# Extra matmuls with discarded results in the attention phase's tensor-engine prologue

A Trainium2 kernel in raw Bass, reviewed for correctness before it was run.

## The reference

~~~python
import jax, jax.numpy as jnp
from jax import lax
import numpy as np
D_MODEL = 1024
BATCH = 1
SEQ = 2048
DEPTH = 1
CHUNK = 64
N_META = 16
HEAD_DIM = 64
A_HEADS = 8
A_KV_HEADS = 2
A_WINDOW = 128
A_WINDOW_CHUNKS = A_WINDOW // CHUNK
B_HEADS = 8
B_KV_RANK = 128
IDX_HEADS = 8
IDX_DIM = 64
TOPK_MAX = 256
B_Q_BLOCK = 64
D_FF = -(-8 * D_MODEL // (3 * 256)) * 256
DEEPNORM_ALPHA = (2 * DEPTH) ** 0.25
DEEPNORM_BETA = (8 * DEPTH) ** -0.25
A_Q = A_HEADS * HEAD_DIM
A_KV = A_KV_HEADS * HEAD_DIM
B_Q = B_HEADS * HEAD_DIM
IN_COLS = (A_Q, A_KV, A_KV, B_Q, B_KV_RANK, IDX_HEADS * IDX_DIM, IDX_DIM, IDX_HEADS, 2 * D_MODEL)
IN_WIDTH = sum(IN_COLS)
kernel_name = "hybrid_swa_sink_dsa_gated_deepnorm"
def layer_norm(x, g, b, eps=1e-5):
    xf = x.astype(jnp.float32)
    mu = jnp.mean(xf, axis=-1, keepdims=True)
    xc = xf - mu
    var = jnp.mean(xc * xc, axis=-1, keepdims=True)
    return (xc * lax.rsqrt(var + eps) * g.astype(jnp.float32) + b.astype(jnp.float32)).astype(x.dtype)
def rms_norm(x, g, eps=1e-6):
    xf = x.astype(jnp.float32)
    ms = jnp.mean(xf * xf, axis=-1, keepdims=True)
    return (xf * lax.rsqrt(ms + eps) * g.astype(jnp.float32)).astype(x.dtype)
def alibi_slopes(n):
    return 2.0 ** (-8.0 * jnp.arange(1, n + 1, dtype=jnp.float32) / n)
def chunk_index(pos):
    return jnp.where(pos < N_META, 0, 1 + (pos - N_META) // CHUNK)
def softmax_with_sink(logits, sink):
    sink_col = jnp.broadcast_to(sink, logits.shape[:-1] + (1,))
    p = jax.nn.softmax(jnp.concatenate([logits, sink_col], axis=-1), axis=-1)
    return p[..., :-1]
def swa_sink_attention(q, k, v, sinks):
    B, L, _ = q.shape
    S = L - N_META
    NC = S // CHUNK
    G = A_HEADS // A_KV_HEADS
    WC = A_WINDOW_CHUNKS * CHUNK
    q = q.reshape(B, L, A_KV_HEADS, G, HEAD_DIM) * (HEAD_DIM ** -0.5)
    k = k.reshape(B, L, A_KV_HEADS, HEAD_DIM)
    v = v.reshape(B, L, A_KV_HEADS, HEAD_DIM)
    slopes = alibi_slopes(A_HEADS).reshape(A_KV_HEADS, G)
    sink = sinks.astype(jnp.float32).reshape(A_KV_HEADS, G)[:, :, None, None]
    qm, km, vm = q[:, :N_META], k[:, :N_META], v[:, :N_META]
    pm = jnp.arange(N_META)
    dist_mm = jnp.abs(pm[:, None] - pm[None, :]).astype(jnp.float32)
    s_mm = jnp.einsum('bqkgd,bskd->bkgqs', qm, km).astype(jnp.float32) - slopes[:, :, None, None] * dist_mm
    p_mm = softmax_with_sink(s_mm, sink).astype(v.dtype)
    o_m = jnp.einsum('bkgqs,bskd->bqkgd', p_mm, vm).reshape(B, N_META, A_Q)
    qr = q[:, N_META:].reshape(B, NC, CHUNK, A_KV_HEADS, G, HEAD_DIM)
    kr = k[:, N_META:].reshape(B, NC, CHUNK, A_KV_HEADS, HEAD_DIM)
    vr = v[:, N_META:].reshape(B, NC, CHUNK, A_KV_HEADS, HEAD_DIM)
    def band(t):
        pad = ((0, 0), (A_WINDOW_CHUNKS - 1, 0), (0, 0), (0, 0), (0, 0))
        tp = jnp.pad(t, pad)
        parts = [tp[:, A_WINDOW_CHUNKS - 1 - w: A_WINDOW_CHUNKS - 1 - w + NC] for w in range(A_WINDOW_CHUNKS - 1, -1, -1)]
        return jnp.concatenate(parts, axis=2)
    kb, vb = band(kr), band(vr)
    c_ids = jnp.arange(NC)
    q_off = jnp.arange(CHUNK)
    j_off = jnp.arange(WC)
    m_ids = jnp.arange(N_META)
    dist_meta = (N_META + c_ids[:, None, None] * CHUNK + q_off[None, :, None] - m_ids[None, None, :]).astype(jnp.float32)
    dist_band = jnp.abs((A_WINDOW_CHUNKS - 1) * CHUNK + q_off[:, None] - j_off[None, :]).astype(jnp.float32)
    band_valid = (c_ids[:, None] - (A_WINDOW_CHUNKS - 1) + j_off[None, :] // CHUNK) >= 0
    s_meta = jnp.einsum('bcqkgd,bmkd->bckgqm', qr, km).astype(jnp.float32)
    s_meta = s_meta - slopes[None, :, :, None, None] * dist_meta[:, None, None]
    s_band = jnp.einsum('bcqkgd,bcskd->bckgqs', qr, kb).astype(jnp.float32)
    s_band = s_band - slopes[:, :, None, None] * dist_band
    s_band = jnp.where(band_valid[:, None, None, None, :], s_band, -jnp.inf)
    p = softmax_with_sink(jnp.concatenate([s_meta, s_band], axis=-1), sink).astype(v.dtype)
    o_r = (jnp.einsum('bckgqm,bmkd->bcqkgd', p[..., :N_META], vm)
           + jnp.einsum('bckgqs,bcskd->bcqkgd', p[..., N_META:], vb)).reshape(B, S, A_Q)
    return jnp.concatenate([o_m, o_r], axis=1)
def dsa_mla_attention(q, c_kv, q_idx, k_idx, w_idx, w_uk, w_uv, topk):
    B, L, _ = q.shape
    n_blk = -(-L // B_Q_BLOCK)
    L_pad = n_blk * B_Q_BLOCK
    q_pos = jnp.arange(L_pad)
    q_chunk = chunk_index(q_pos)
    k_chunk = chunk_index(jnp.arange(L))
    slopes = alibi_slopes(B_HEADS)
    k_idx32 = k_idx.astype(jnp.float32)
    def to_blocks(t):
        t = jnp.pad(t, [(0, 0), (0, L_pad - L)] + [(0, 0)] * (t.ndim - 2))
        return jnp.moveaxis(t.reshape((B, n_blk, B_Q_BLOCK) + t.shape[2:]), 1, 0)
    xs = (to_blocks(q.reshape(B, L, B_HEADS, HEAD_DIM)),
          to_blocks(q_idx.reshape(B, L, IDX_HEADS, IDX_DIM)),
          to_blocks(w_idx),
          q_pos.reshape(n_blk, B_Q_BLOCK),
          q_chunk.reshape(n_blk, B_Q_BLOCK))
    def block(args):
        qb, qib, wb, tpos, tchunk = args
        visible = k_chunk[None, :] <= tchunk[:, None]
        rel = jax.nn.relu(jnp.einsum('bqhd,bsd->bqhs', qib.astype(jnp.float32), k_idx32))
        score = jnp.einsum('bqh,bqhs->bqs', wb.astype(jnp.float32), rel)
        score = jnp.where(visible[None], score, -jnp.inf)
        top_val, top_idx = lax.top_k(score, topk)
        valid = top_val > -jnp.inf
        c_sel = jax.vmap(lambda c, i: c[i])(c_kv, top_idx)
        q_lat = jnp.einsum('bqhd,hrd->bqhr', qb, w_uk)
        logits = jnp.einsum('bqhr,bqkr->bhqk', q_lat, c_sel).astype(jnp.float32) * (HEAD_DIM ** -0.5)
        dist = jnp.abs(tpos[None, :, None] - top_idx).astype(jnp.float32)
        logits = logits - slopes[None, :, None, None] * dist[:, None]
        logits = jnp.where(valid[:, None], logits, -jnp.inf)
        p = jax.nn.softmax(logits, axis=-1).astype(c_sel.dtype)
        ctx = jnp.einsum('bhqk,bqkr->bqhr', p, c_sel)
        o = jnp.einsum('bqhr,hrd->bqhd', ctx, w_uv)
        return o.reshape(B, B_Q_BLOCK, B_Q)
    out = lax.map(block, xs)
    return jnp.moveaxis(out, 0, 1).reshape(B, L_pad, B_Q)[:, :L]
def hybrid_layer(h, w_in, b_gate, kv_norm_g, w_uk, w_uv, k_idx_g, k_idx_b, sinks, w_o_a, w_o_b, w_out,
                 ln1_g, ln1_b, w_ff_gate, w_ff_up, w_ff_down, ln2_g, ln2_b, topk):
    proj = h @ w_in
    split_points = np.cumsum(IN_COLS)[:-1].tolist()
    qa, ka, va, qb, cb, qi, ki, wi, gates = jnp.split(proj, split_points, axis=-1)
    y_a = swa_sink_attention(qa, ka, va, sinks) @ w_o_a
    c_kv = rms_norm(cb, kv_norm_g)
    k_idx = layer_norm(ki, k_idx_g, k_idx_b)
    w_idx = wi * (IDX_HEADS ** -0.5 * IDX_DIM ** -0.5)
    y_b = dsa_mla_attention(qb, c_kv, qi, k_idx, w_idx, w_uk, w_uv, topk) @ w_o_b
    g = jax.nn.sigmoid(gates + b_gate)
    g_a, g_b = g[..., :D_MODEL], g[..., D_MODEL:]
    mix = (g_a * y_a + g_b * y_b) @ w_out
    h = layer_norm(DEEPNORM_ALPHA * h + mix, ln1_g, ln1_b)
    ff = (jax.nn.silu(h @ w_ff_gate) * (h @ w_ff_up)) @ w_ff_down
    return layer_norm(DEEPNORM_ALPHA * h + ff, ln2_g, ln2_b)
def setup_inputs(seed: int = 0) -> dict:
    key = jax.random.key(seed)
    ks = jax.random.split(key, 24)
    def nrm(k, shape, scale):
        return jax.random.normal(k, shape, jnp.float32) * scale
    beta = DEEPNORM_BETA
    return {
        "x": nrm(ks[0], (BATCH, SEQ, D_MODEL), 1.0),
        "meta_tokens": nrm(ks[1], (N_META, D_MODEL), 1.0),
        "ln0_g": 1.0 + nrm(ks[2], (D_MODEL,), 0.02),
        "ln0_b": nrm(ks[3], (D_MODEL,), 0.02),
        "w_in": nrm(ks[4], (DEPTH, D_MODEL, IN_WIDTH), D_MODEL ** -0.5),
        "b_gate": nrm(ks[5], (DEPTH, 2 * D_MODEL), 0.02),
        "kv_norm_g": 1.0 + nrm(ks[6], (DEPTH, B_KV_RANK), 0.02),
        "w_uk": nrm(ks[7], (DEPTH, B_HEADS, B_KV_RANK, HEAD_DIM), B_KV_RANK ** -0.5),
        "w_uv": nrm(ks[8], (DEPTH, B_HEADS, B_KV_RANK, HEAD_DIM), B_KV_RANK ** -0.5),
        "k_idx_g": 1.0 + nrm(ks[9], (DEPTH, IDX_DIM), 0.02),
        "k_idx_b": nrm(ks[10], (DEPTH, IDX_DIM), 0.02),
        "sinks": nrm(ks[11], (DEPTH, A_HEADS), 0.5),
        "w_o_a": nrm(ks[12], (DEPTH, A_Q, D_MODEL), A_Q ** -0.5 * beta),
        "w_o_b": nrm(ks[13], (DEPTH, B_Q, D_MODEL), B_Q ** -0.5 * beta),
        "w_out": nrm(ks[14], (DEPTH, D_MODEL, D_MODEL), D_MODEL ** -0.5 * beta),
        "ln1_g": 1.0 + nrm(ks[15], (DEPTH, D_MODEL), 0.02),
        "ln1_b": nrm(ks[16], (DEPTH, D_MODEL), 0.02),
        "w_ff_gate": nrm(ks[17], (DEPTH, D_MODEL, D_FF), D_MODEL ** -0.5),
        "w_ff_up": nrm(ks[18], (DEPTH, D_MODEL, D_FF), D_MODEL ** -0.5),
        "w_ff_down": nrm(ks[19], (DEPTH, D_FF, D_MODEL), D_FF ** -0.5 * beta),
        "ln2_g": 1.0 + nrm(ks[20], (DEPTH, D_MODEL), 0.02),
        "ln2_b": nrm(ks[21], (DEPTH, D_MODEL), 0.02),
    }
def reference(x, meta_tokens, ln0_g, ln0_b, w_in, b_gate, kv_norm_g, w_uk, w_uv, k_idx_g, k_idx_b, sinks,
              w_o_a, w_o_b, w_out, ln1_g, ln1_b, w_ff_gate, w_ff_up, w_ff_down, ln2_g, ln2_b):
    B, S, D = x.shape
    topk = min(TOPK_MAX, S // 4)
    meta = jnp.broadcast_to(meta_tokens[None].astype(x.dtype), (B, N_META, D))
    h = layer_norm(jnp.concatenate([meta, x], axis=1), ln0_g, ln0_b)
    for l in range(DEPTH):
        h = hybrid_layer(h, w_in[l], b_gate[l], kv_norm_g[l], w_uk[l], w_uv[l], k_idx_g[l], k_idx_b[l], sinks[l],
                         w_o_a[l], w_o_b[l], w_out[l], ln1_g[l], ln1_b[l], w_ff_gate[l], w_ff_up[l], w_ff_down[l],
                         ln2_g[l], ln2_b[l], topk)
    return h[:, N_META:]
_drawn_inputs = setup_inputs
def setup_inputs(seed=0):
    import zlib
    import numpy as np
    out = dict(_drawn_inputs(seed))
    spreads = {}
    factors = {'meta_tokens': 8.0,
     'b_gate': 8.0,
     'kv_norm_g': 8.0,
     'k_idx_g': 5.134,
     'k_idx_b': 6.364,
     'sinks': 8.0,
     'ln1_g': 2.748,
     'ln1_b': 2.729,
     'ln2_g': 2.953,
     'ln2_b': 2.749}
    for name, (base, spread) in spreads.items():
        noise = np.random.default_rng([zlib.crc32(name.encode()), seed]).standard_normal(out[name].shape)
        drawn = base * np.exp(spread * noise) if base else spread * noise
        out[name] = __import__('jax').numpy.asarray(drawn.astype(out[name].dtype))
    for name, factor in factors.items():
        out[name] = (out[name] * factor).astype(out[name].dtype)
    return out
~~~

## The kernel before

This version passed the check below.

Parts that the change does not touch are left out, as marked.

~~~python
from contextlib import ExitStack
import concourse.bass as bass
from concourse import mybir
ALU = mybir.AluOpType
ACT = mybir.ActivationFunctionType
AX = mybir.AxisListType.X
F32 = mybir.dt.float32
F32R = mybir.dt.float32r
I32 = mybir.dt.int32
BF16 = mybir.dt.bfloat16
P = 128
D = 1024
KT = D // P
SEQ = 2048
META = 16
L = SEQ + META
CHUNK = 64
HEADS = 8
DH = 64
TOPK = 256
DFF = 2816
FT = DFF // P
GROUP = 512
NG = SEQ // GROUP
TPG = GROUP // P
ALPHA = 2.0 ** 0.25
PAD = CHUNK
LP = L + PAD
BIG = 1e37
MARK = -3e38
R_QA, R_KA, R_VA, R_QB, R_CB, R_QI, R_KI, R_WI, R_GATE = 0, 512, 640, 768, 1280, 1408, 1920, 1984, 2048
SPLIT_CHUNKS = 16
GATE_COL = 1992
FIRST_CHUNKS, KEY_CHUNKS = [4, 5, 10, 15, 11, 12, 13, 14], 4
WIN = 2 * CHUNK + CHUNK
WA = META + WIN
TINY, TOP = 2.0 ** -126, 3e38
MANTISSA = 23
EXPONENTS = [64, 32, 16, 8, 4, 2, 1]
ROUNDS = len(EXPONENTS) + 1 + MANTISSA
TILES = SEQ // P
STEPS = TILES * HEADS
WH = WA // 2
PT = 4
IDX_AHEAD = 4 * HEADS
LATE = TILES // 2 - 2
LATE_STEPS = {LATE: 37, LATE + 1: 71}
FIRST_STEP, LAST_STEP = -IDX_AHEAD - 7, max(HEADS * (2 * LATE - 2) + 10, STEPS - IDX_AHEAD + 1)
RELOAD_STEPS = 1
WIDEST, RELS = 976, 3
OWN_SEARCHES = 3
PRODUCTS = ["A11", "A12", "S2", "S1", "S3", "A22", "S4"]
DOWN = ["A11", "A12", "S2", "S1", "S3", "S4", "A22"]
CELL, NPASS, RING, LEAD = 4 * GROUP, 2, 4, 3
def f32(ap):
    return ap.bitcast(F32)
class Scope(ExitStack):
# ... lines 58 to 60 left out
    def sb(self, name, shape, dt=F32):
        return self.enter_context(self.nc.sbuf_tensor(f"{self.tag}_{name}", shape, dt))
    def ps(self, name, shape):
        return self.enter_context(self.nc.psum_tensor(f"{self.tag}_{name}", shape, F32))
    def sem(self, name):
        self.all_sems.append(self.enter_context(self.nc.semaphore(f"{self.tag}_{name}")))
# ... lines 67 to 113 left out
OTHERS = [0, 1, 2, 3, 6, 7, 8, 9] + list(range(SPLIT_CHUNKS, 2 * SPLIT_CHUNKS))
UNITS, LOADS = unit_order()
LAST_OF_LOAD = {k: max(u for u, x in enumerate(UNITS) if x[2] == k) for k in range(len(LOADS))}
LAST_OF_GROUP = {g: max(u for u, x in enumerate(UNITS) if x[1] == g) for g in range(NG)}
PIECE_STEPS = piece_steps()
# ... lines 119 to 124 left out
def project_and_select(nc, x, meta_tokens, ln0_g, ln0_b, w_in, b_gate, kv_norm_g, k_idx_g, k_idx_b, h0, proj, v_nat, h_kept, c_kept, dist_kept, late_score, w_uk, wuk_t):
    c_nat_kept, c_hi_kept, c_lo_kept = c_kept
    with Scope(nc, "pj") as s:
# ... lines 128 to 142 left out
        with Scope(nc, "ln") as a:
# ... lines 144 to 155 left out
            half_ln = a.sb("half", [P, 1])
            part = [late_score[0][:, c, D:D + GROUP] for c in range(2)] + [wuk_t[:, :, :].rearrange("p j c -> p (j c)")]
            zeros = part[0]
            turned = [a.ps(f"turned{u}", [P, KT, P]) for u in range(2)]
# ... lines 160 to 169 left out
            TOKENS = [(META + P * i, P, P * i) for i in range(TILES)] + [(0, META, None)]
            NT, NF = len(TOKENS), len(FIRST_CHUNKS)
            SUMS = [(g, c) for g in range(NG) for c in range(NF)] + [(NG, c) for c in range(KEY_CHUNKS)]
# ... lines 173 to 184 left out
            with nc.Block() as block:
# ... lines 186 to 297 left out
                def _(pe):
                    def turn(i):
                        n = TOKENS[i][1]
                        pe.wait_ge(h_ready, i + 1)
# ... lines 302 to 319 left out
                    for i in range(NT):
                        turn(i)
                        for _ in sums_behind(i):
                            sums(done)
# ... lines 324 to 368 left out
        with Scope(nc, "se") as a:
# ... lines 370 to 376 left out
            kb, rstd, neg_scale, undo = a.sb("kb", [P, DH]), a.sb("rstd", [P, 2]), a.sb("neg_scale", [P, HEADS // 2]), a.sb("undo", [P, 2])
            count, wanted, sign = a.sb("count", [P, 2]), a.sb("wanted", [P, 2]), a.sb("sign", [P, 2])
            cg = a.sb("cg", [P, P])
            cin, kin, vin = a.sb("cin", [P, P]), a.sb("kin", [DH, P]), a.sb("vin", [P, P])
# ... lines 381 to 408 left out
            KEY_TILES = [(j, min(P, L - j)) for j in range(0, L, P)]
            NK = len(KEY_TILES)
# ... lines 411 to 438 left out
            with nc.Block() as block:
# ... lines 440 to 523 left out
                def _(pool):
# ... lines 525 to 551 left out
                    def orient(q, c):
                        w = width(2 * q + c)
                        pool.wait_ge(count_ready[c], (ROUNDS + 1) * (q - 1) + 1 if c else q + ROUNDS * handed(q))
                        pool.tensor_scalar(one(sign, c), one(count, c), float(2 * TOPK - w if c else TOPK), 2.0, ALU.is_ge, ALU.mult)
                        pool.memset(one(cand, c), -1.0 if c else 1.0)
                        pool.drain()
# ... lines 558 to 567 left out
                    def judge(q, c, r):
# ... lines 569 to 571 left out
                        if r < len(EXPONENTS):
                            up, down = 2.0 ** EXPONENTS[r], 2.0 ** -EXPONENTS[r]
                            pool.tensor_scalar(one(step, c), one(count, c), one(wanted, c), up - down, ALU.is_ge, ALU.mult)
                            pool.drain()
                            pool.tensor_scalar(one(cand, c), one(step, c), down, one(cand, c), ALU.add, ALU.mult).then_inc(cand_ready[c], 1)
                        elif r == len(EXPONENTS):
                            pool.tensor_scalar(one(step, c), one(count, c), one(wanted, c), 0.5, ALU.is_ge, ALU.mult)
                            pool.drain()
                            pool.tensor_scalar(one(cand, c), one(step, c), 0.5, one(cand, c), ALU.add, ALU.mult)
# ... lines 581 to 587 left out
                        elif c:
                            pool.tensor_scalar(one(step, c), one(count, c), one(wanted, c), -1.0, ALU.is_ge, ALU.add)
                            pool.drain()
                            pool.tensor_tensor(one(step, c), one(step, c), steps[:, c, MANTISSA - 1:MANTISSA], ALU.mult)
                            pool.drain()
                            pool.tensor_tensor(one(kth, c), one(cand, c), one(step, c), ALU.add)
                        else:
                            i = r - len(EXPONENTS) - 1
                            pool.tensor_scalar(one(step, c), one(count, c), one(wanted, c), steps[:, c, i:i + 1], ALU.is_ge, ALU.mult)
                            pool.drain()
                            if i < MANTISSA - 1:
# ... lines 599 to 662 left out
                def _(pe):
# ... lines 664 to 698 left out
                    def index(m, b):
# ... lines 700 to 707 left out
                        for a in range(0, wb, 512):
                            n = min(512, wb - a)
                            cols = slice(a0 + a, a0 + a + n)
                            pe.matmul(big_i[i % 2][:, a:a + n], qi_2[t % 2][:, h, :], ki_hi[:, cols], start=True, stop=False)
                            last = pe.matmul(big_i[i % 2][:, a:a + n], qi_2[t % 2][:, h, :], ki_lo[:, cols], start=False, stop=True)
                        last.then_inc(idx_ready, 1)
                    def turn_constants():
# ... lines 715 to 734 left out
                def _(act):
# ... lines 736 to 778 left out
                    def orient(q):
                        t = 2 * q + 1
                        act.wait_ge(idx_done, t + 1)
                        if q > 1:
                            act.wait_ge(fix_ready, q - 1)
                        act.activation(junk_s[:, 0:width(t)], score_of(t), ACT.Sign, accum_out=one(count, 1)).then_inc(count_ready[1], 1)
                    def flip(q):
                        t = 2 * q + 1
# ... lines 787 to 789 left out
                    def tally(q, r):
# ... lines 791 to 793 left out
                        else:
                            act.drain()
                            act.activation(verdict[:, :], one(count, 1), ACT.Sign, bias=limit[:, :])
                            act.drain()
                            act.activation(one(cand, 1), verdict[:, :], ACT.Identity, scale=steps[:, 1, i:i + 1], bias=one(cand, 1))
                            act.drain()
                        act.activation(junk_s[:, 0:width(t)], score_of(t), ACT.Sign, bias=one(cand, 1), accum_out=one(count, 1)).then_inc(count_ready[1], 1)
                    def part_b(n, half):
                        q, r = search_b(n, half)
# ... lines 803 to 814 left out
                    for j in range(HEADS // 2):
                        act.activation(wuk_t[:, j, :], nat[:, j * P:j * P + P], ACT.Copy, scale=neg_scale[:, j:j + 1])
                    act.drain()
                    act.sem_inc(widx_ready, 1)
# ... lines 819 to 843 left out
                def _(dve):
# ... lines 845 to 889 left out
                    def orient(q):
                        if handed(q):
                            dve.wait_ge(kth_ready[0], handed(q))
                        dve.tensor_scalar(junk_v[:, 0:width(2 * q)], score_of(2 * q), 0.0, None, ALU.is_ge, ALU.add, accum_out=one(count, 0)).then_inc(count_ready[0], 1)
                    def flip(q):
                        dve.wait_ge(sign_ready[0], q)
                        dve.tensor_scalar(score_of(2 * q), score_of(2 * q), one(sign, 0), None, ALU.mult)
                        dve.drain()
                    def decide(r):
                        dve.drain()
                        if r < len(EXPONENTS):
                            up, down = 2.0 ** EXPONENTS[r], 2.0 ** -EXPONENTS[r]
                            dve.tensor_scalar(one(step, 0), one(count, 0), one(wanted, 0), up - down, ALU.is_ge, ALU.mult)
                            dve.drain()
                            dve.tensor_scalar(one(cand, 0), one(step, 0), down, one(cand, 0), ALU.add, ALU.mult)
                        elif r == len(EXPONENTS):
                            dve.tensor_scalar(one(step, 0), one(count, 0), one(wanted, 0), 0.5, ALU.is_ge, ALU.mult)
                            dve.drain()
                            dve.tensor_scalar(one(cand, 0), one(step, 0), 0.5, one(cand, 0), ALU.add, ALU.mult)
# ... lines 909 to 914 left out
                        else:
                            i = r - len(EXPONENTS) - 1
                            below = min(i + 1, MANTISSA - 1)
                            dve.tensor_scalar(one(step, 0), one(count, 0), one(wanted, 0), steps[:, 0, i:i + 1], ALU.is_ge, ALU.mult)
                            dve.drain()
                            dve.scalar_tensor_tensor(out=one(kth if i == MANTISSA - 1 else cand, 0), in0=one(cand, 0), scalar=steps[:, 0, below:below + 1],
# ... lines 921 to 927 left out
                    def tally(q, r):
# ... lines 929 to 931 left out
                        else:
                            decide(r - 1)
                        last = dve.tensor_scalar(junk_v[:, 0:width(t)], score_of(t), one(cand, 0), None, ALU.is_ge, ALU.add, accum_out=one(count, 0))
                        if not own:
                            last.then_inc(count_ready[0], 1)
# ... lines 937 to 1015 left out
                    def distances(t):
# ... lines 1017 to 1022 left out
                        dve.scalar_tensor_tensor(out=dist[:, w - P:w], in0=query_key[:, w - P:w], scalar=float(-P * t), in1=dist[:, w - P:w],
                                                 op0=ALU.subtract, op1=ALU.max, reverse0=True)
                        dve.drain()
                        dve.sem_inc(dist_ready, 1)
# ... lines 1027 to 1071 left out
def attention(nc, proj, v_nat, wuk_t, w_uv, sinks, attn, c_kept, dist_kept, score, done_with):
    c_nat_kept, c_hi_kept, c_lo_kept = c_kept
    with Scope(nc, "at") as s:
# ... lines 1075 to 1102 left out
        undo = s.sb("undo", [P, 4])
        count, wanted, sign = s.sb("count", [P, 2]), s.sb("wanted", [P, 2]), s.sb("sign", [P, 2])
        step, base, cand = s.sb("step", [P, 2]), s.sb("base", [P, 2]), s.sb("cand", [P, 2])
        kth, fix_count, fix_cand = s.sb("kth", [P, 4]), s.sb("fix_count", [P, 1]), s.sb("fix_cand", [P, 1])
# ... lines 1107 to 1110 left out
        big_l = [s.ps(f"big_l{u}", [P, 1024]) for u in range(2)]
        turn = [s.ps(f"turn{u}", [P, 512]) for u in range(2)]
        misc, ctx = s.ps("misc", [P, 512]), s.ps("ctx", [P, 4, P])
        id_ready, const_ready, w_loaded, c_loaded = s.sem("id_ready"), s.sem("const_ready"), s.sem("w_loaded"), s.sems("c_loaded")
# ... lines 1115 to 1180 left out
        with nc.Block() as block:
# ... lines 1182 to 1247 left out
            def _(pool):
# ... lines 1249 to 1283 left out
                def orient(q, c):
                    w = width(2 * q + c)
                    pool.wait_ge(count_ready[c], 1 + nth(q, ROUNDS + 1))
                    pool.tensor_scalar(one(sign, c), one(count, c), float(2 * TOPK - w if c else TOPK), 2.0, ALU.is_ge, ALU.mult)
                    pool.memset(one(cand, c), -1.0 if c else 1.0)
                    pool.drain()
# ... lines 1290 to 1299 left out
                def judge(q, c, r):
# ... lines 1301 to 1303 left out
                    if r < len(EXPONENTS):
                        up, down = 2.0 ** EXPONENTS[r], 2.0 ** -EXPONENTS[r]
                        pool.tensor_scalar(one(step, c), one(count, c), one(wanted, c), up - down, ALU.is_ge, ALU.mult)
                        pool.drain()
                        pool.tensor_scalar(one(cand, c), one(step, c), down, one(cand, c), ALU.add, ALU.mult).then_inc(cand_ready[c], 1)
                    elif r == len(EXPONENTS):
                        pool.tensor_scalar(one(step, c), one(count, c), one(wanted, c), 0.5, ALU.is_ge, ALU.mult)
                        pool.drain()
                        pool.tensor_scalar(one(cand, c), one(step, c), 0.5, one(cand, c), ALU.add, ALU.mult)
# ... lines 1313 to 1319 left out
                    elif c:
                        pool.tensor_scalar(one(step, c), one(count, c), one(wanted, c), -1.0, ALU.is_ge, ALU.add)
                        pool.drain()
                        pool.tensor_tensor(one(step, c), one(step, c), steps[:, c, MANTISSA - 1:MANTISSA], ALU.mult)
                        pool.drain()
                        pool.tensor_tensor(one(kth, k_of(c, q)), one(cand, c), one(step, c), ALU.add)
                    else:
                        i = r - len(EXPONENTS) - 1
                        pool.tensor_scalar(one(step, c), one(count, c), one(wanted, c), steps[:, c, i:i + 1], ALU.is_ge, ALU.mult)
                        pool.drain()
                        if i < MANTISSA - 1:
# ... lines 1331 to 1354 left out
                    pool.tensor_tensor(one(kth, k_of(1, q)), one(kth, k_of(1, q)), one(step, 1), ALU.subtract)
                    pool.drain()
                    pool.tensor_tensor(one(kth, k_of(1, q)), one(kth, k_of(1, q)), one(sign, 1), ALU.mult).then_inc(kth_ready[1], 1)
                    pool.drain()
                def search(n):
                    q, r = late_round(n)
                    if r == -1:
                        orient(q, 0)
                        orient(q, 1)
                    if q and 0 <= r < ROUNDS:
                        judge(q, 0, r)
                        judge(q, 1, r)
                    if r == ROUNDS - 1:
                        settle_a(q)
                        settle_first(q)
                    if r == ROUNDS + 1:
                        settle_second(q)
                scale_query(0)
                for n in range(STEPS):
                    t, h = divmod(n, HEADS)
                    if h == 0 and t:
                        divisor_b(t - 1)
                    if h == 1 and t:
                        divide(0, t - 1, rden_a)
                    if h == 3 and t:
                        divide(1, t - 1, rden_b)
                    if h == 4 and t + 1 < TILES:
                        scale_query(t + 1)
                    if h == 7:
                        divisor_a(t)
                    search(n)
                divisor_b(TILES - 1)
                divide(0, TILES - 1, rden_a)
                divide(1, TILES - 1, rden_b)
            @block.tensor
            def _(pe):
                def absorb(t, n):
                    if n == 0:
                        pe.wait_ge(qb_loaded, 16 * (t + 1))
                    if misc_at["absorbed", t, n]:
                        pe.wait_ge(misc_free, misc_at["absorbed", t, n])
                    r = slice(n * DH, n * DH + DH)
                    for j in range(HEADS // 2):
                        last = pe.matmul(misc[:, j * P:j * P + P], wuk_t[r, j, :], qb[r, j, :], start=True, stop=True)
                    last.then_inc(misc_ready, 1)
                def logits(n, b):
                    t, h = divmod(n, HEADS)
                    a0, wb = blocks(t)[b]
                    if h == 0 and b == 0:
                        pe.wait_ge(misc_free, misc_at["absorbed", t, 1] + 1)
                    i = log_at["log", n, b]
                    if i >= 2:
                        pe.wait_ge(log_free, i - 1)
                    if h == 0 and b == 0 and t in (0, 2):
                        pe.wait_ge(c_loaded[t // 2], (64, 32)[t // 2])
                    for a in range(0, wb, 512):
                        m = min(512, wb - a)
                        cols = slice(a0 + a, a0 + a + m)
                        last = matmul3(pe, big_l[i % 2][:, a:a + m], ql_hi[t % 2][:, h, :], ql_lo[t % 2][:, h, :], c_hi[:, cols], c_lo[:, cols], True, True)
                    last.then_inc(log_ready, 1)
                def window_logits(t, n):
                    pe.wait_ge(q_scaled, t + 1)
                    i = log_at["window", t, n]
                    pe.wait_ge(log_free, i - 1)
                    for h in range(4 * n, 4 * n + 4):
                        r = slice(h % 2 * DH, h % 2 * DH + DH)
                        at = h % 2 * 512 + h // 2 % 2 * 256
                        last = pe.matmul(big_l[i % 2][:, at:at + WA], qa[r, h // 2, :], k_win[r, n, :], start=True, stop=True)
                    last.then_inc(log_ready, 1)
                def transpose(item):
                    u, k = turn_at[item]
                    kind, n, f = item
                    if kind == "window":
                        pe.wait_ge(exp_a, 4 * n + f + 1)
                    elif f == 0:
                        pe.wait_ge(p_ready, n + 1)
                    if k:
                        pe.wait_ge(turn_free[u], k)
                    if kind == "window":
                        for m in range(4):
                            h, b = 2 * f + m // 2, m % 2
                            last = pe.transpose(turn[u][0:WH, m * P:m * P + P], u_a[:, h, b * WH:b * WH + WH], ident[:, :])
                    else:
                        for m, (a, rows) in enumerate(fours(n // HEADS)[f]):
                            last = pe.transpose(turn[u][0:rows, m * P:m * P + P], u_b[n % 3][:, a:a + rows], ident[:, :])
                    last.then_inc(turn_ready[u], 1)
                def weigh(item):
                    u, k = turn_at[item]
                    v, _ = pt_at[item]
                    kind, n, f = item
                    if kind == "window" and f == 0:
                        pe.wait_ge(misc_free, misc_at["product_a", n])
                        pe.wait_ge(v_loaded, 32 * (n + 1))
                    if kind == "latent" and f == 0:
                        if n:
                            pe.wait_ge(ctx_free, n)
                    pe.wait_ge(turn_free[u], k + 1)
                    if kind == "window":
                        for m in range(4):
                            h, b = 2 * f + m // 2, m % 2
                            kv = h // 4
                            last = pe.matmul(misc[:, h * DH:h * DH + DH], p_t[v][0:WH, m, :], v_win[:, b, kv * DH:kv * DH + DH],
                                             start=(b == 0), stop=(b == 1))
                    else:
                        w = width(n // HEADS)
                        for m, (a, rows) in enumerate(fours(n // HEADS)[f]):
                            last = pe.matmul(ctx[:, 0, :], c_nat[0:rows, a:a + P], p_t[v][0:rows, m, :], start=(a == 0), stop=(a + rows == w))
                    last.then_inc(pt_free[v], 1)
                    if kind == "window" and f == 3:
                        pe.drain()
                        pe.sem_inc(misc_ready, 1)
                def transpose_output(branch, t):
                    u, k = turn_at["out", t, branch]
                    pe.wait_ge(o_ready, 2 * t + 1 + branch)
                    if k:
                        pe.wait_ge(turn_free[u], k)
                    for j in range(4):
                        last = pe.transpose(turn[u][:, j * P:j * P + P], o_nat[branch][:, j * P:j * P + P], ident[:, :])
                    last.then_inc(turn_ready[u], 1)
                def expand(t):
                    pe.wait_ge(misc_free, misc_at["product_b", t])
                    pe.wait_ge(ctx_free, HEADS * (t + 1))
                    for h in range(HEADS):
                        last = pe.matmul(misc[:, h * DH:h * DH + DH], ctx_t[:, h, :], wuv[:, h, :], start=True, stop=True)
                    last.then_inc(misc_ready, 1)
                absorb(0, 0)
                absorb(0, 1)
                logits(0, 0)
                logits(1, 0)
                logits(2, 0)
                pe.wait_ge(id_ready, 1)
                pe.wait_ge(w_loaded, 16 * 5)
                for n in range(STEPS):
                    t, h = divmod(n, HEADS)
                    turned, weighed = transposed_in(n), weighed_in(n)
                    for item in turned[0][:2]:
                        if item[0] == "out":
                            transpose_output(item[2], item[1])
                        else:
                            transpose(item)
                    if h == 1 and t:
                        expand(t - 1)
                    for item in weighed[0][:1]:
                        weigh(item)
                    for item in turned[0][2:]:
                        if item[0] == "out":
                            transpose_output(item[2], item[1])
                        else:
                            transpose(item)
                    if h == 1:
                        window_logits(t, 0)
                    for item in weighed[0][1:]:
                        weigh(item)
                    if log_blocks(n + 2) > 1:
                        logits(n + 2, 1)
                    for item in turned[1][:2]:
                        transpose(item)
                    for item in weighed[1][:1]:
                        weigh(item)
                    for item in turned[1][2:]:
                        transpose(item)
                    if h == 1:
                        window_logits(t, 1)
                    for item in weighed[1][1:]:
                        weigh(item)
                    if h in (2, 3) and t + 1 < TILES:
                        absorb(t + 1, h - 2)
                    for b in range(2, log_blocks(n + 2)):
                        logits(n + 2, b)
                    if n + 3 < STEPS:
                        logits(n + 3, 0)
                for item in transposed_in(STEPS - 1)[1]:
                    weigh(item)
                transpose_output(0, TILES - 1)
                expand(TILES - 1)
                transpose_output(1, TILES - 1)
            @block.scalar
            def _(act):
# ... lines 1533 to 1549 left out
                def evacuate(item):
# ... lines 1551 to 1556 left out
                    if kv:
                        act.wait_ge(pt_free[v], kv)
                    act.activation(p_t[v][0:rows, 0:many, :], turn[u][0:rows, 0:many * P].rearrange("p (m q) -> p m q", m=many),
                                   ACT.Copy).then_inc(turn_free[u], 1)
                def evacuate_context(n):
# ... lines 1562 to 1570 left out
                def store(branch, t):
                    u, k = turn_at["out", t, branch]
                    act.wait_ge(turn_ready[u], k + 1)
                    if t:
                        act.wait_ge(attn_stored, 32 * t)
                    act.activation(o_t[branch][:, :, :], turn[u][:, :].rearrange("p (j q) -> p j q", j=4), ACT.Copy).then_inc(turn_free[u], 1)
                    act.drain()
                    act.sem_inc(out_ready, 1)
                def orient(q):
                    t = 2 * q + 1
                    act.activation(junk_s[:, 0:width(t)], late(t), ACT.Sign, accum_out=one(count, 1)).then_inc(count_ready[1], 1)
                def flip(q):
                    t = 2 * q + 1
# ... lines 1584 to 1586 left out
                def tally(q, r):
# ... lines 1588 to 1590 left out
                    else:
                        act.drain()
                        act.activation(verdict[:, :], one(count, 1), ACT.Sign, bias=limit[:, :])
                        act.drain()
                        act.activation(one(cand, 1), verdict[:, :], ACT.Identity, scale=steps[:, 1, i:i + 1], bias=one(cand, 1))
                        act.drain()
                    act.activation(junk_s[:, 0:width(t)], late(t), ACT.Sign, bias=one(cand, 1), accum_out=one(count, 1)).then_inc(count_ready[1], 1)
                def search(n):
                    q, r = late_round(n)
# ... lines 1600 to 1640 left out
            def _(dve):
# ... lines 1642 to 1737 left out
                def distances(t):
# ... lines 1739 to 1741 left out
                    dve.scalar_tensor_tensor(out=d[:, w - P:w], in0=query_key[:, w - P:w], scalar=float(-P * t), in1=d[:, w - P:w],
                                             op0=ALU.subtract, op1=ALU.max, reverse0=True)
                    dve.drain()
                def orient(q):
                    t = 2 * q
                    dve.tensor_scalar(junk_v[:, 0:width(t)], late(t), 0.0, None, ALU.is_ge, ALU.add, accum_out=one(count, 0)).then_inc(count_ready[0], 1)
                def flip(q):
                    dve.wait_ge(sign_ready[0], 1 + nth(q, 1))
                    dve.tensor_scalar(late(2 * q), late(2 * q), one(sign, 0), None, ALU.mult)
                    dve.drain()
                def tally(q, r):
                    t = 2 * q
                    dve.wait_ge(cand_ready[0], r + 1 + nth(q, ROUNDS))
                    dve.tensor_scalar(junk_v[:, 0:width(t)], late(t), one(cand, 0), None, ALU.is_ge, ALU.add,
                                      accum_out=one(count, 0)).then_inc(count_ready[0], 1)
                def tally_fix(q):
                    t = 2 * q + 1
# ... lines 1759 to 1778 left out
                for u in range(2):
                    dve.memset(turn[u][:, :], 0.0)
                dve.drain()
                latent(0, 0)
# ... lines 1783 to 1815 left out
def mix_and_ffn(nc, proj, attn, h0, h1_turned_d, h1_nat, comb, f_kept, down_comb, w_o_a, w_o_b, w_out, ln1_g, ln1_b, w_gate, w_up, w_down,
                ln2_g, ln2_b, out, outer):
    with Scope(nc, "ff") as s:
# ... lines 1819 to 1895 left out
        for g in range(NG):
            for n in range(KT):
                order.append((n % 2, ("mix", g, n)))
                if turned_behind(g, n) is not None:
                    order.append((2 + turned_behind(g, n) % 2, ("turn", g - 1, turned_behind(g, n))))
            order += [(a, ("sum", g, a)) for a in range(TPG)]
        order += [(3, ("turn", NG - 1, a)) for a in range(TPG)]
        pair_at = {}
        for a in range(TPG):
            for i, item in enumerate(x for p, x in order if p == a):
                pair_at[item] = (a, i)
        FREED = [sum(p == a for p, _ in order) for a in range(TPG)]
        LAST_TURNS = {5 + 2 * a: a for a in range(TPG)}
        NQ, NI = len(PRODUCTS), FT // 2
        after = NI * (NQ - 1)
        NORMS = {after + k: (0, 0, a) for a, k in enumerate((1, 4, 8, 12))} | {after + k: (0, 1, a) for a, k in enumerate((16, 20, 24, 28))}
        NORMS |= {after + NI * NQ + k: (1, 0, a) for a, k in enumerate((1, 4, 6, 8))}
        HALF_STATS = {after + NI * NQ + k: a for a, k in enumerate((2, 5, 7, 9))}
        PER_IT = 2 * NQ
        F_STEPS, D_STEPS = NPASS * NI * PER_IT, NPASS * NQ * NI
        Z, X, W = 0, 2, 4
        SLOTS = len(f_q)
        H_JOBS = {(0, 1 + k): ("h", 1, k) for k in range(TPG)}
        W_JOBS = {(0, 5 + k): ("w", 0, k) for k in range(5)} | {(1, 1 + k): ("w", 0, 5 + k) for k in range(NI - 5)}
        JOBS = [("h", 0, k) for k in range(TPG)] + list((H_JOBS | W_JOBS).values())
        job_of = H_JOBS | W_JOBS
        LATE_JOBS = TPG + len([at for at in job_of if at[0] == 0])
        FSUMS = ["S1", "S3", "S2", "S4"]
# ... lines 1924 to 1949 left out
        with nc.Block() as block:
# ... lines 1951 to 2243 left out
            def _(act):
# ... lines 2245 to 2271 left out
                def turned_h1(g, a):
# ... lines 2273 to 2276 left out
                    if g == 2 and a == 0:
                        act.wait_ge(job_stored[0], 16)
                    pair = pair_at["turn", g, a][0]
                    for b in range(2):
                        act.wait_ge(h1_turned, 2 * TPG * g + 2 * a + b + 1)
# ... lines 2282 to 2476 left out
            def _(dve):
# ... lines 2478 to 2591 left out
                def gather(p, q, a):
# ... lines 2593 to 2595 left out
                    else:
                        dve.wait_ge(d_used, NI * (n + 1))
                    h, b, first = {0: (0, 0, True), 1: (0, 0, False), 2: (0, 1, True), 3: (1, 1, True), 4: (1, 1, False), 5: (0, 1, False), 6: (1, 0, True)}[q]
                    if first:
                        dve.wait_ge(resid_loaded[h], (16 * (1 + TPG * p) if h == 0 else 16 * (p + 1)))
# ... lines 2601 to 2717 left out
            def _(pe):
                def weights(u, use):
                    pe.wait_ge(hi_ready[u], use + 1)
                    pe.wait_ge(lo_ready[u], use + 1)
                def turned(dst, u, first, count, hi, lo, hi_first, waits=None):
                    for c in range(count):
                        if waits is not None:
                            pe.wait_ge(att_lo_ready, waits + c + 1)
                        w = slice((first + c) * P, (first + c) * P + P)
                        last = matmul3(pe, dst, w_hi[u][:, w], w_lo[u][:, w], hi[:, hi_first + c, :], lo[:, hi_first + c, :],
                                       c == 0, c == count - 1)
                    return last
                def mix(g, n):
# ... lines 2731 to 2752 left out
                def project_out(g):
                    for c in range(KT):
                        weights(c % 2, use1(g, KT + c))
                        pe.wait_ge(mix_lo_ready, KT * g + c + 1)
                        if c == 0:
                            natural(0, True, False, mix_hi, mix_lo, 0, (2, 3, 0, 1), [pair_at["sum", g, a][1] for a in range(TPG)])
                        else:
                            natural(c % 2, False, c == KT - 1, mix_hi, mix_lo, c)
                def turn(g, a):
                    pair, i = pair_at["turn", g, a]
                    pe.wait_ge(h1_ready, TPG * g + a + 1)
                    if i:
# ... lines 2765 to 2818 left out
                for g in range(NG):
                    for n in range(KT):
                        mix(g, n)
                        if turned_behind(g, n) is not None:
                            turn(g - 1, turned_behind(g, n))
                    project_out(g)
                for step in range(F_STEPS):
                    product(step)
                    if step in LAST_TURNS:
                        turn(NG - 1, LAST_TURNS[step])
                for d in range(D_STEPS):
                    down(d)
def build(nc, x, meta_tokens, ln0_g, ln0_b, w_in, b_gate, kv_norm_g, w_uk, w_uv, k_idx_g, k_idx_b, sinks, w_o_a, w_o_b,
          w_out, ln1_g, ln1_b, w_ff_gate, w_ff_up, w_ff_down, ln2_g, ln2_b, out, phases=4):
    h0 = nc.dram_tensor("h0", (L, D), F32, kind="Internal").ap()
    proj = nc.dram_tensor("proj", (4096, LP), F32, kind="Internal").ap()
    v_nat = nc.dram_tensor("v_nat", (LP, P), F32, kind="Internal").ap()
    attn = nc.dram_tensor("attn", (D, SEQ), F32, kind="Internal").ap()
    h_kept = nc.dram_tensor("h_kept", (2, 2, P, KT * GROUP), F32, kind="Internal").ap()
    c_kept = (nc.dram_tensor("c_nat_kept", (L, P), F32, kind="Internal").ap(), nc.dram_tensor("c_hi_kept", (P, L), F32, kind="Internal").ap(),
              nc.dram_tensor("c_lo_kept", (P, L), F32, kind="Internal").ap())
    dist_kept = nc.dram_tensor("dist_kept", (TILES, P, L), F32, kind="Internal").ap()
    with Scope(nc, "out") as outer:
# ... lines 2842 to 2849 left out
        if phases > 3:
            h1_turned = nc.dram_tensor("h1_turned", (NG, P, KT, GROUP), F32, kind="Internal").ap()
            h1_nat = nc.dram_tensor("h1_nat", (NG, P, TPG * D), F32, kind="Internal").ap()
            comb = nc.dram_tensor("comb", (NPASS, 4, P, 4, GROUP), F32, kind="Internal").ap()
            f_kept = nc.dram_tensor("f_kept", (NPASS, len(PRODUCTS), P, FT // 2, GROUP), F32, kind="Internal").ap()
            down_comb = nc.dram_tensor("down_comb", (4, P, FT // 2, GROUP), F32, kind="Internal").ap()
            mix_and_ffn(nc, proj, attn, h0, h1_turned, h1_nat, comb, f_kept, down_comb, w_o_a[0], w_o_b[0], w_out[0], ln1_g, ln1_b,
                        w_ff_gate[0], w_ff_up[0], w_ff_down[0], ln2_g, ln2_b, out, outer)
_INS = ["x", "meta_tokens", "ln0_g", "ln0_b", "w_in", "b_gate", "kv_norm_g", "w_uk", "w_uv", "k_idx_g", "k_idx_b", "sinks",
        "w_o_a", "w_o_b", "w_out", "ln1_g", "ln1_b", "w_ff_gate", "w_ff_up", "w_ff_down", "ln2_g", "ln2_b"]
def kernel(**inputs):
# ... lines 2861 to 2865 left out
    for name in _INS:
        a = np.ascontiguousarray(inputs[name])
        arrays[f"in_{name}"] = a
        args.append(nc.dram_tensor(f"in_{name}", a.shape, mybir.dt.from_np(a.dtype), kind="ExternalInput").ap())
    args.append(nc.dram_tensor("out_0", (1, SEQ, D), F32, kind="ExternalOutput").ap())
# ... lines 2871 to 2874 left out
~~~

## The change

The attention phase opens with the tensor engine mostly idle, since it waits for the first query tile, for the first evacuations of `misc` and for the first latent queries. A helper `unread(count)` issues full-width matmuls of `wuk_t` against itself into the transpose bank `turn[0]`, whose contents nobody consumes at that point. Fifteen of them are spread over the prologue so that the PE clock is already at its full rate when the real stream of matmuls begins. No result depends on them.

~~~diff
--- before.py
+++ after.py
@@ -1396,8 +1396,11 @@
                     r = slice(n * DH, n * DH + DH)
                     for j in range(HEADS // 2):
                         last = pe.matmul(misc[:, j * P:j * P + P], wuk_t[r, j, :], qb[r, j, :], start=True, stop=True)
                     last.then_inc(misc_ready, 1)
+                def unread(count):
+                    for _ in range(count):
+                        pe.matmul(turn[0][:, :], wuk_t[:, 0, :], wuk_t[:, :, :].rearrange("p j c -> p (j c)"), start=True, stop=True)
                 def logits(n, b):
                     t, h = divmod(n, HEADS)
                     a0, wb = blocks(t)[b]
                     if h == 0 and b == 0:
@@ -1476,12 +1479,15 @@
                     pe.wait_ge(ctx_free, HEADS * (t + 1))
                     for h in range(HEADS):
                         last = pe.matmul(misc[:, h * DH:h * DH + DH], ctx_t[:, h, :], wuv[:, h, :], start=True, stop=True)
                     last.then_inc(misc_ready, 1)
+                unread(6)
                 absorb(0, 0)
                 absorb(0, 1)
+                unread(5)
                 logits(0, 0)
                 logits(1, 0)
+                unread(4)
                 logits(2, 0)
                 pe.wait_ge(id_ready, 1)
                 pe.wait_ge(w_loaded, 16 * 5)
                 for n in range(STEPS):
~~~

## The check

The check is the build for the chip, then a run in the instruction-level simulator with its race detector on. The run must end, and the outputs must be finite and agree with the reference within bounds. The ways it can end:

A. it passes
B. a data race: two accesses to the same memory (SBUF, PSUM or DRAM) that nothing orders, a PSUM bank conflict among them
C. a semaphore race: a wait that different increments can meet, or an increment or clear that is not ordered with a wait and can change what the wait sees
D. deadlock or hang: instructions wait on each other for ever, whether the build finds the cycle, the simulator stops, or the run times out
E. NaN or inf turns up in an output or on the way
F. wrong values: finite, but they differ from the reference by more than the check allows
G. a read of memory that was never written or still holds another tile's data, or an access out of bounds
H. the build refuses the kernel: no space, an operand or instruction that the hardware rules do not allow, or a check of the builder such as low-precision accumulation
I. the chip stops the program with an error

## The review, before the run

The change adds only PE instructions. They read `wuk_t`, write `turn[0]`, and carry no wait and no increment.

**1. `turn[0]`: DVE against PE (least trusted).** The DVE program of the same block contains `for u in range(2): dve.memset(turn[u][:, :], 0.0)`, then `dve.drain()`, then `latent(0, 0)`. The memset covers all 128 partitions and all 512 fp32 columns of `turn[0]`, which is one whole 2 KiB bank. Each `unread` matmul writes exactly the same bytes through `turn[0][:, :]`.

In the earlier version PE first touched `turn` in the main loop. That came after a wait on probabilities, which follow the memset.

Now `unread(6)` is the first thing PE executes in the block, before the `qb_loaded` wait in `absorb(0, 0)`. Both possible orders were tried:
- Memset before `unread(6)`: PE has executed no wait yet, so nothing can hold it back.
- `unread(6)` before memset: the helper has no `then_inc`. PE's first signal is `last.then_inc(misc_ready, 1)` at the end of `absorb(0, 0)`. No wait on it that could precede the memset is visible.

The two may also meet in time. Both sit at the front of their engines' streams, it seems, just after the block begins. Six 512-column matmuls take at least 6 × 512/1.2 ≈ 2.6 µs with a cold array, even at one pass each. The memset is 512 elements at 0.96 GHz, about 0.5 µs plus fixed cost. Likely this is an unordered write against write in one bank, on all four quadrants. The Trainium skill's PSUM page says that TensorE and VectorE in the same bank and quadrant at once raise `PSUM_COLLISION`, without arbitration.

**2. `unread(5)` and `unread(4)`.** `absorb(0, 1)` waits on `misc_free` if `misc_at["absorbed", 0, 1]` is non-zero. If it is 1 and DVE gives the increment after the memset and its drain, `unread(5)` is ordered. `unread(4)` comes after `logits(0, 0)`, which waits for `misc_at["absorbed", 0, 1] + 1`, so it is later still. If so, these two look safe.

**3. Later users of `turn[0]`.** Transposes write it from the same PE queue, and matmuls complete in program order. ACT evacuates only after `turn_ready`, which `unread` never raises. The counts of `turn_ready` and `turn_free` are unchanged.

**4. Values.** The memset appears to exist so that an evacuation of `0:rows` finds finite data where a shorter transpose wrote fewer rows. `weigh` uses only `p_t[v][0:rows, m, :]` for each piece, so finite leftovers from `wuk_t` products do not reach the result. Whichever write won, the output should agree. The fault is one of ordering, not of numbers.

**5. `wuk_t`.** It is a persistent buffer filled in the previous phase. `absorb` already reads both partition halves of it with no semaphore of its own, so the full-tensor read is initialised. No write to it is visible in this block.

**6. Shapes and rules.** The stationary operand `wuk_t[:, 0, :]` is [128, 128]. The moving operand flattens 4 × 128 to 512 columns, and the earlier phase uses the same rearrange. The output is [128, 512] fp32, exactly one bank. `start=True, stop=True` opens no accumulation group across calls, and `turn[0]` shares its bank with nothing: 4 + 2 + 1 + 1 = 8 banks.

**7. Deadlock and semaphores.** No wait or increment was added or moved, so no cycle and no new semaphore race can arise.

The remaining doubt is whether the detector counts a matmul whose output is overwritten unread. A write-write overlap across engines in PSUM should count.

Chances: A 7%, B 86%, C 1%, D 1%, E 1%, F 1%, G 1%, H 1%, I 1%.

Forecast: B

## The result

The version failed with a data race.

~~~text
PsumBankConflict: PSUM bank conflict (core 0): DVE WRITE(at_turn0) and the earlier PE WRITE(at_turn0) both use PSUM bank 4, partitions 0-31, and nothing orders them: the earlier instruction is PE instruction #4213 and engine DVE is only synchronized with PE instructions through #4208. Two engines may not access one 2048-byte PSUM bank within the same 32-partition quadrant at the same time, reads included and whether or not their bytes overlap (here partitions 0-127 on PE and 0-127 on DVE): the bank is one single-ported RAM per partition and the hardware does not arbitrate. On trn2 the NEFF runs to completion and NRT reports TRAINIUM_NC_ERROR_TYPE_PSUM_COLLISION (NRT_EXEC_COMPLETED_WITH_ERR, code 1004), a colliding read can return corrupted data and a colliding Activation or DVE write is mostly dropped; measured for every pairing of a PE write, an Activation read or write and a DVE read or write in one block, clean across quadrants and across banks. Order the two with a semaphore wait, or put them on different banks. (neuron-cc's scheduler fences such pairs, in a pass concourse does not run; Tile serializes the accesses to each PSUM bank.)
Prior Instruction I-13194 :  PE Matmult out=[dt.float32@at_turn0_set:[[512, 128], [1, 512]]] in=[dt.float32@late_wuk_t_set:[[512, 128], [1, 512]], dt.float32@late_wuk_t_set:[[512, 128], [1, 128]]] start_tensor_calc=True stop_tensor_calc=True tile_size=(128, 128) tile_position=(0, 0) 
Current Instruction I-22061 : DVE Memset out=[dt.float32@at_turn0_set:[[512, 128], [1, 512]]] mode=Const constant=0 
~~~

## The repair

A later version passed the same check. Against the failing version:

~~~diff
--- before.py
+++ after.py
@@ -1393,19 +1393,19 @@
                         pe.wait_ge(qb_loaded, 16 * (t + 1))
                     if misc_at["absorbed", t, n]:
                         pe.wait_ge(misc_free, misc_at["absorbed", t, n])
                     r = slice(n * DH, n * DH + DH)
                     for j in range(HEADS // 2):
                         last = pe.matmul(misc[:, j * P:j * P + P], wuk_t[r, j, :], qb[r, j, :], start=True, stop=True)
                     last.then_inc(misc_ready, 1)
                 def unread(count):
                     for _ in range(count):
-                        pe.matmul(turn[0][:, :], wuk_t[:, 0, :], wuk_t[:, :, :].rearrange("p j c -> p (j c)"), start=True, stop=True)
+                        pe.matmul(ctx[:, :, :].rearrange("p j c -> p (j c)"), wuk_t[:, 0, :], wuk_t[:, :, :].rearrange("p j c -> p (j c)"), start=True, stop=True)
                 def logits(n, b):
                     t, h = divmod(n, HEADS)
                     a0, wb = blocks(t)[b]
                     if h == 0 and b == 0:
                         pe.wait_ge(misc_free, misc_at["absorbed", t, 1] + 1)
                     i = log_at["log", n, b]
                     if i >= 2:
                         pe.wait_ge(log_free, i - 1)
                     if h == 0 and b == 0 and t in (0, 2):
~~~

## Why

**Cause.** The helper added by the change writes the transpose bank:

`pe.matmul(turn[0][:, :], wuk_t[:, 0, :], wuk_t[:, :, :].rearrange("p j c -> p (j c)"), start=True, stop=True)`

The DVE program of the same block clears that bank before its first `latent`:

`for u in range(2): dve.memset(turn[u][:, :], 0.0)`

Both cover 128 partitions by 512 fp32 columns, which is one whole 2 KiB bank in all four quadrants.

**Why nothing orders them.** `unread` contains no `wait_ge` and no `then_inc`. The call `unread(6)` stands before `absorb(0, 0)`, so PE reaches it before the prologue's first wait, `pe.wait_ge(qb_loaded, 16 * (t + 1))`. PE's first signal in the prologue, `last.then_inc(misc_ready, 1)`, comes after all six matmuls. That signal reaches DVE before the memset, through ACT's `ql_hi_ready` and DVE's `low_absorbed`, so `unread(6)` is ordered. `unread(5)` is not: it comes after `absorb(0, 1)`, PE has not waited for the memset there, and by the tool's message DVE had waited for no PE instruction later than #4208 when the memset ran.

Before the change PE first wrote `turn` in the main loop, behind the prologue's waits, and the memset was safely earlier. That version passed.

**The message.** The prior instruction is a PE Matmult with both inputs from `late_wuk_t_set` and its output in `at_turn0_set`. Among the printed lines only `unread` has that form. The current instruction is the DVE Memset of the same tensor with constant 0. The tool says DVE is synchronised with PE only through #4208 and that the matmul is #4213, so the matmul lies beyond DVE's last synchronisation. In the simulated run the matmul came first and the memset second. With no ordering, the reverse is also possible.

If each `pe.matmul` and `pe.transpose` counts as one instruction, #4208 is the last matmul of `absorb(0, 1)`, and #4213 is the fifth of the five in `unread(5)`. The printed lines alone do not settle that numbering. The code order points to `unread(5)`: before the memset DVE's `low_absorbed(0, 1)` waits for work that follows `absorb(0, 1)`, and `unread(5)` is what PE issues next. `unread(5)` and `unread(4)` follow the `misc_free` waits of `absorb` and `logits`, but `low_absorbed` raises `misc_free` before the memset, so those waits do not order them after it.

**The repair.** One line changes: the output becomes `ctx[:, :, :].rearrange("p j c -> p (j c)")`. `ctx` is `[P, 4, P]` fp32, again one full bank, so the matmul shape is the same.

The printed memset loop touches only `turn[u]`. The first printed use of `ctx` after the discarded matmuls is the latent branch of `weigh`, on PE, with `start=(a == 0)`. It follows all fifteen discarded matmuls in the same queue, and the skill's PSUM page says matmul writes land in issue order. That start matmul overwrites `ctx[:, 0, :]`, so the leftovers cannot reach the sum. Any evacuation of `ctx` has to wait for work that PE signals after that.

This cures the fault, because no printed instruction of another engine touches that bank while the discarded matmuls run, and the detector found no unordered access to it. It does not merely hide the access from the detector. The repaired version passed the same check. The places and counts of the `unread` calls are unchanged and were not the fault in themselves.

Keeping `turn[0]` and making PE wait, after `absorb(0, 1)` and before `unread(5)`, on a new DVE semaphore raised after the memset would also order the two, but that is not run. It could delay the very matmuls that were meant to start early.

## On a chip

It can do harm on a chip: the skill's PSUM page says two engines in one bank and quadrant at once raise `PSUM_COLLISION`, the run completes with status 1004, and a colliding VectorE write is mostly dropped. The tool's message says the same. Whether the two overlap on a given chip run depends on timing, and no chip run is shown.

## The review in hindsight

The review was right in letter, bank, engines and kind of access. The useful step was to ask for an edge in each direction: "PE has executed no wait yet, so nothing can hold it back", and then that the helper "has no `then_inc`"; but it was applied to `unread(6)`, which the `misc_ready` increments of `absorb` order before the memset through ACT's `ql_hi_ready`. It also argued that the output should agree whichever write won, which no run shown tests, and so did not forecast wrong numbers.

One real flaw is the call: the review named `unread(6)`, but the matmul in the message is from `unread(5)`. "Both sit at the front of their engines' streams" does not hold for DVE, which runs `low_absorbed(0, 0)` and `low_absorbed(0, 1)` before the memset. The time estimate built on it was not needed, since a missing edge alone decides a race. The treatment of `unread(5)` was rightly made conditional, but the condition does not hold, since `low_absorbed` raises `misc_free` before the memset, and the summary "look safe" is wrong.

## What to carry to other kernels

When instructions with discarded results are added to warm an engine, treat their output as a real write: list every other engine's access to that bank, initialising memsets included. A bank that looks idle at the start of a phase may be the one another engine is clearing. Code moved or added ahead of an engine's first wait in a block lacks the ordering that this wait and later ones give to later uses of the same buffer. For a scratch target, check what orders the bank's earlier uses before the discarded writes, whether an accumulation group is open in it, whether its next use overwrites what they leave, and whether every other engine's next access waits for a signal given after them.
